# A change to a kernel

A Trainium2 kernel in Tile. Each change is traced through the code before it is run; then its result is given, and at the end why.

## The inputs

From the reference program:

~~~python
D_MODEL = 1024
BATCH = 1
SEQ = 512
DEPTH = 1
SB_HEADS = 8
SB_HEAD_DIM = 64
SB_WIDTH = SB_HEADS * SB_HEAD_DIM
SB_BLOCK = 128
POOL_WINDOWS = (2, 4, 8, 16)
POOL_GROUPS = 4
POOL_GROUP_DIM = 64
POOL_WIDTH = POOL_GROUPS * POOL_GROUP_DIM
GM_GROUPS = 4
GM_GROUP_DIM = 64
GM_WIDTH = GM_GROUPS * GM_GROUP_DIM
GM_CHUNK = 128
N_BRANCH = 3
D_FF = 4 * D_MODEL
RMS_EPS = 1e-6
IN_SIZES = (SB_WIDTH, SB_WIDTH, SB_WIDTH, POOL_WIDTH, GM_WIDTH, GM_WIDTH, N_BRANCH * D_MODEL)
D_IN = sum(IN_SIZES)
IN_SPLITS = tuple(int(s) for s in np.cumsum(IN_SIZES)[:-1])
kernel_name = "hybrid_stickbreak_pool_gmlp_block"
_drawn_inputs = setup_inputs
def setup_inputs(seed: int = 0) -> dict:
    key = jax.random.key(seed)
    ks = jax.random.split(key, 18)
    def nrm(k, shape, scale):
        return jax.random.normal(k, shape, jnp.float32) * scale
    def gain(k, shape):
        return 1.0 + 0.05 * jax.random.normal(k, shape, jnp.float32)
    return {
        "x": nrm(ks[0], (BATCH, SEQ, D_MODEL), 1.0),
        "w_in": nrm(ks[1], (DEPTH, D_MODEL, D_IN), D_MODEL ** -0.5),
        "w_pool": nrm(ks[2], (DEPTH, POOL_GROUPS, POOL_GROUP_DIM, POOL_GROUP_DIM), POOL_GROUP_DIM ** -0.5),
        "pool_scale": gain(ks[3], (DEPTH, POOL_WIDTH)),
        "gm_gain": gain(ks[4], (DEPTH, GM_WIDTH)),
        "w_spatial": nrm(ks[5], (DEPTH, GM_GROUPS, GM_CHUNK, GM_CHUNK), GM_CHUNK ** -0.5),
        "b_spatial": gain(ks[6], (DEPTH, GM_GROUPS, GM_CHUNK)),
        "w_br_sb": nrm(ks[7], (DEPTH, SB_WIDTH, D_MODEL), SB_WIDTH ** -0.5),
        "w_br_pool": nrm(ks[8], (DEPTH, POOL_WIDTH, D_MODEL), POOL_WIDTH ** -0.5),
        "w_br_gm": nrm(ks[9], (DEPTH, GM_WIDTH, D_MODEL), GM_WIDTH ** -0.5),
        "w_out": nrm(ks[10], (DEPTH, D_MODEL, D_MODEL), D_MODEL ** -0.5),
        "g_mix_pre": gain(ks[11], (DEPTH, D_MODEL)),
        "g_mix_post": gain(ks[12], (DEPTH, D_MODEL)),
        "g_ff_pre": gain(ks[13], (DEPTH, D_MODEL)),
        "g_ff_post": gain(ks[14], (DEPTH, D_MODEL)),
        "w_ff_in": nrm(ks[15], (DEPTH, D_MODEL, D_FF), D_MODEL ** -0.5),
        "w_ff_out": nrm(ks[16], (DEPTH, D_FF, D_MODEL), D_FF ** -0.5),
    }
def setup_inputs(seed=0):
    import zlib
    import numpy as np
    out = dict(_drawn_inputs(seed))
    spreads = {}
    factors = {'gm_gain': 4.758, 'b_spatial': 3.078}
    for name, (base, spread) in spreads.items():
        noise = np.random.default_rng([zlib.crc32(name.encode()), seed]).standard_normal(out[name].shape)
        drawn = base * np.exp(spread * noise) if base else spread * noise
        out[name] = __import__('jax').numpy.asarray(drawn.astype(out[name].dtype))
    for name, factor in factors.items():
        out[name] = (out[name] * factor).astype(out[name].dtype)
    return out
~~~

## The kernel

This version passes the check below.

~~~python
from contextlib import ExitStack
from itertools import chain
import concourse.bass as bass
import concourse.tile as tile
from concourse import mybir
from concourse._compat import with_exitstack
from concourse.masks import make_identity
F32 = mybir.dt.float32
F32R = mybir.dt.float32r
BF16 = mybir.dt.bfloat16
I32 = mybir.dt.int32
AF = mybir.ActivationFunctionType
ALU = mybir.AluOpType
PSUM = bass.MemoryType.PSUM
P = 128
T = 512
D = 1024
NT = T // P
KD = D // P
HEADS = 8
DH = 64
FF = 4096
EPS = 1e-6
GELU_C = 0.044715
GELU_S = 1.5957691216057308
C_Q, C_K, C_V, C_P, C_U, C_GV, C_G = 0, 512, 1024, 1536, 1792, 2048, 2304
CHUNK = 1024
AHEAD = 3
RAW, HL = 3, 6
FILLS = (2, 1, 2, 6)
WARM = 13
V_ORDER = [("x", 0), ("w",), (0, 0), ("x", 1), ("w",), (0, 1), (1, 0), (1, 1), ("w",), (0, 2), (1, 2),
           ("x", 2), (2, 0), (2, 1), (2, 2), ("w",), (0, 3), (1, 3), (2, 3), ("x", 3), (3, 0), (3, 1),
           (3, 2), (3, 3)]
@with_exitstack
def trunk_layer(ctx: ExitStack, tc: tile.TileContext, x, w_in, w_pool, pool_scale, gm_gain,
                w_spatial, b_spatial, w_br_sb, w_br_pool, w_br_gm, w_out, g_mix_pre,
                g_mix_post, g_ff_pre, g_ff_post, w_ff_in, w_ff_out, out):
    nc = tc.nc
    x2 = x[0]
    o2 = out[0]
    cst = ctx.enter_context(tc.tile_pool(name="cst", bufs=1))
    wp = ctx.enter_context(tc.tile_pool(name="wp", bufs=1))
    sb = ctx.enter_context(tc.tile_pool(name="sb", bufs=1))
    sm = ctx.enter_context(tc.tile_pool(name="sm", bufs=4))
    RINGS = {"main": 18, "out": 16, "tmp": 12, "nb": 2, "be": 2, "a": 4}
    def slot(ring, name, dt=F32):
        return sb.tile([P, T], dt, name=name, tag=ring, bufs=RINGS[ring])
    w_in_k = w_in[0].rearrange("(k p) n -> p k n", p=P)
    w_out_k = w_out[0].rearrange("(k p) n -> p k n", p=P)
    ff_in_k = w_ff_in[0].rearrange("(k p) n -> p k n", p=P)
    ff_out_k = w_ff_out[0].rearrange("(k p) n -> p k n", p=P)
    br_sb_k = w_br_sb[0].rearrange("(k p) n -> p k n", p=P)
    br_pool_k = w_br_pool[0].rearrange("(k p) n -> p k n", p=P)
    br_gm_k = w_br_gm[0].rearrange("(k p) n -> p k n", p=P)
    plan = []
    def plan_cols(w, c0, n=256):
        first = len(plan)
        for k in range(0, w.shape[1], CHUNK // n):
            plan.append([w[:, k:k + CHUNK // n, c0:c0 + n]])
        return range(first, len(plan))
    use = {}
    use["v"] = plan_cols(w_in_k, C_V, 512)
    def plan_qk(hp):
        first = len(plan)
        for w0 in (C_Q, C_K):
            plan.append([w_in_k[:, :, w0 + hp * P:w0 + hp * P + P]])
        return range(first, len(plan))
    use["qk0"] = plan_qk(0)
    use["qk1"] = plan_qk(1)
    use["u"] = plan_cols(w_in_k, C_U)
    use["qk2"] = plan_qk(2)
    use["gv"] = plan_cols(w_in_k, C_GV)
    use["qk3"] = plan_qk(3)
    use["p"] = plan_cols(w_in_k, C_P)
    PARTS = 2
    def plan_part(dd):
        for b in (1, 2):
            use["g", b, dd] = plan_cols(w_in_k, C_G + b * D + dd * 256)
        use["br", dd] = range(len(plan), len(plan) + 1)
        plan.append([br_pool_k[:, :, dd * 256:dd * 256 + 256],
                     br_gm_k[:, :, dd * 256:dd * 256 + 256]])
    for dd in range(PARTS):
        plan_part(dd)
    for dd in range(KD // 2):
        if dd >= PARTS:
            plan_part(dd)
        use["g", 0, dd] = plan_cols(w_in_k, C_G + dd * 256)
        use["sb", dd] = range(len(plan), len(plan) + 1)
        plan.append([br_sb_k[:, :, dd * 256:dd * 256 + 256]])
    for hf in range(2):
        use["wo", hf] = plan_cols(w_out_k, hf * 512, 512)
    NB = 4
    FT = FF // P // NB
    for b in range(NB):
        for f in range(0, FT, 2):
            use["f1", b, f] = plan_cols(ff_in_k, (b * FT + f) * P)
        for hf in range(2):
            use["f2", b, hf] = plan_cols(ff_out_k[:, b * FT:(b + 1) * FT, :], hf * 512, 512)
    loaded, made = [], []
    def load_chunk():
        raw = wp.tile([P, CHUNK], F32, name="raw", bufs=RAW)
        at = 0
        for v in plan[len(loaded)]:
            _, a, b = v.shape
            nc.sync.dma_start(raw[:, at:at + a * b].rearrange("p (a b) -> p a b", a=a), v)
            at += a * b
        loaded.append(raw)
    def split_chunk():
        if len(loaded) == len(made):
            load_chunk()
        raw = loaded[len(made)]
        hi = wp.tile([P, CHUNK], F32R, name="whi", bufs=HL)
        lo = wp.tile([P, CHUNK], F32R, name="wlo", bufs=HL)
        nc.scalar.copy(hi, raw)
        nc.vector.tensor_sub(lo, raw, hi.bitcast(F32))
        at = 0
        outs = []
        for v in plan[len(made)]:
            _, a, b = v.shape
            outs.append(tuple(t[:, at:at + a * b].rearrange("p (a b) -> p a b", a=a)
                              for t in (hi, lo)))
            at += a * b
        made.append(outs)
    def weights(key):
        r = use[key]
        while len(made) < min(len(plan), r.stop + AHEAD):
            split_chunk()
        return [made[i] for i in r]
    def by_k(chunks):
        return [(h[:, k, :], l[:, k, :]) for (h, l), in chunks for k in range(h.shape[1])]
    def split(src, hi, lo, scale=None):
        if scale is None:
            nc.scalar.copy(hi, src)
            nc.vector.tensor_sub(lo, src, hi.bitcast(F32))
        else:
            nc.scalar.activation(hi, src, AF.Copy, scale=scale)
            nc.vector.scalar_tensor_tensor(lo, src, scale, hi.bitcast(F32), ALU.mult,
                                           ALU.subtract)
    def mm3(ps, left, right, first, last):
        (lh, ll), (rh, rl) = left, right
        nc.tensor.matmul(ps, lhsT=lh, rhs=rh, start=first, stop=False)
        nc.tensor.matmul(ps, lhsT=lh, rhs=rl, start=False, stop=False)
        nc.tensor.matmul(ps, lhsT=ll, rhs=rh, start=False, stop=last)
    def cut(pair, s):
        return pair[0][:, s], pair[1][:, s]
    def rstd(ssq, n, name):
        v = sm.tile([P, 1], F32, name=name + "v")
        nc.vector.tensor_scalar(v, ssq, 1.0 / n, EPS, ALU.mult, ALU.add)
        r = sm.tile([P, 1], F32, name=name + "r")
        nc.gpsimd.tensor_tensor(r, v, mhalf, ALU.pow)
        return r
    def rstd2(two, name):
        s = sm.tile([P, 1], F32, name=name + "s")
        nc.vector.tensor_add(s, two[:, 0:1], two[:, 1:2])
        return rstd(s, D, name)
    def square_sum(src, acc):
        nc.scalar.activation(slot("tmp", "junk"), src, AF.Square, accum_out=acc)
    def norm(xt, gain):
        two = sm.tile([P, 2], F32, name="n2")
        for g in range(2):
            square_sum(xt[g], two[:, g:g + 1])
        r = rstd2(two, "n")
        hn = []
        for g in range(2):
            hn.append(slot("tmp", "hn"))
            nc.vector.scalar_tensor_tensor(hn[g], xt[g], r, gain[g], ALU.mult, ALU.mult)
        return hn
    def transpose_to(hn, hT, t, banks):
        for g in range(2):
            pt = banks(g).rearrange("p (j t) -> p j t", j=4)
            for j in range(4):
                nc.tensor.transpose(pt[:, j, :], hn[g][:, j * P:(j + 1) * P], ident)
            ks, ts_ = slice(4 * g, 4 * g + 4), slice(t * P, (t + 1) * P)
            split(pt, hT[0][:, ks, ts_], hT[1][:, ks, ts_])
    def load_x(t, ring):
        xt = [slot(ring, "xt") for _ in range(2)]
        for g in range(2):
            nc.sync.dma_start(xt[g], x2[t * P:(t + 1) * P, g * T:(g + 1) * T])
        return xt
    def bcast_row(src, tiles):
        for g, t in enumerate(tiles):
            n = t.shape[1]
            nc.sync.dma_start(
                t, src[g * n:(g + 1) * n].rearrange("(o n) -> o n", o=1).broadcast_to([P, n]))
        return tiles
    psum = ctx.enter_context(tc.tile_pool(name="psum", bufs=1, space=PSUM))
    def bank(tag, name, dt=F32):
        return psum.tile([P, T], dt, name=name, tag=tag,
                         bufs={"mm": 3, "z": 2, "tr": 2, "av": 1}[tag])
    xts = [None] * NT
    xts[0] = load_x(0, "out")
    gpre = bcast_row(g_mix_pre[0], [slot("nb", "gpre") for _ in range(2)])
    load_chunk()
    xts[1] = load_x(1, "out")
    load_chunk()
    load_chunk()
    xts[2] = load_x(2, "out")
    load_chunk()
    xts[3] = load_x(3, "out")
    warm = slot("a", "warm").bitcast(BF16)[:, :T]
    nc.vector.memset(warm, 0.0)
    wps = bank("av", "warm")
    for _ in range(WARM):
        nc.tensor.matmul(wps, lhsT=warm[:, :P], rhs=warm, start=True, stop=True)
    ident = cst.tile([P, P], F32, name="ident")
    make_identity(nc, ident)
    mhalf = cst.tile([P, 1], F32, name="mhalf")
    nc.gpsimd.memset(mhalf, -0.5)
    zeros = cst.tile([P, 1], F32, name="zeros")
    nc.gpsimd.memset(zeros, 0.0)
    def act_pair():
        return tuple(sb.tile([P, KD, T], F32R, name=f"hT{n}", tag=f"hT{n}", bufs=1)
                     for n in range(2))
    if True:
        hT = act_pair()
        def h_at(k, ts_=slice(0, T)):
            return hT[0][:, k, ts_], hT[1][:, k, ts_]
        vT = [None] * NT
        psv = [None] * NT
        def v_part(t, c):
            if c == 0:
                psv[t] = bank("mm", "psv")
            wk = by_k([made[c]])
            for j, w in enumerate(wk):
                k = c * len(wk) + j
                mm3(psv[t], h_at(k, slice(t * P, (t + 1) * P)), w, k == 0, k == KD - 1)
            if c == len(use["v"]) - 1:
                vT[t] = [slot("main", "v", F32R).rearrange("p (h a d) -> p h a d", h=4, a=2)
                         for _ in range(2)]
                for g in range(2):
                    split(psv[t][:, g * 256:(g + 1) * 256].rearrange("p (h d) -> p h d", h=4),
                          vT[t][g][:, :, 0, :], vT[t][g][:, :, 1, :])
        def norm_tile(t):
            transpose_to(norm(xts[t], gpre), hT, t, lambda g: bank("z", "trx"))
        for step in V_ORDER:
            if step[0] == "x":
                norm_tile(step[1])
            elif step[0] == "w":
                split_chunk()
            else:
                v_part(*step)
        def proj(wk, c):
            ps = bank("mm", "psc")
            for k in range(KD):
                mm3(ps, cut(wk[k], slice(c, c + P)), h_at(k), k == 0, k == KD - 1)
                yield
            return ps
        oT = [None] * 4
        qk = [None] * 4
        HALF = (slice(0, DH), slice(DH, P))
        def qk_pair(hp):
            cq, ck = weights(f"qk{hp}")
            up, dn = HALF
            ps = yield from proj(by_k([cq]), 0)
            xq = [slot("main", "xq", F32R) for _ in range(2)]
            ql = slot("tmp", "ql", F32R)
            nc.scalar.copy(xq[0], ps)
            nc.vector.tensor_sub(ql, ps, xq[0].bitcast(F32))
            nc.scalar.copy(xq[1][dn, :], ps[dn, :])
            nc.scalar.copy(xq[0][dn, :], ql[up, :])
            nc.scalar.copy(xq[1][up, :], ql[dn, :])
            ps = yield from proj(by_k([ck]), 0)
            kh = [slot("main", "kh", F32R) for _ in range(2)]
            kl = slot("main", "kl", F32R)
            nc.scalar.copy(kh[0], ps)
            nc.vector.tensor_sub(kl, ps, kh[0].bitcast(F32))
            nc.scalar.copy(kh[1][up, :], ps[dn, :])
            nc.scalar.copy(kh[1][dn, :], ps[dn, :])
            nc.scalar.copy(kh[0][dn, :], ps[up, :])
            qk[hp] = xq, kh, kl
        def stick_scores(hp, i):
            xq, kh, kl = qk[hp]
            n = (i + 1) * P
            tsl = slice(i * P, n)
            zs = [bank("z", "z") for _ in range(2)]
            for j in range(2):
                nc.tensor.matmul(zs[j][:, :n], lhsT=xq[j][:, tsl], rhs=kh[j][:, :n], start=True,
                                 stop=False)
            for j in range(2):
                nc.tensor.matmul(zs[j][:, :n], lhsT=xq[j][HALF[j], tsl], rhs=kl[HALF[j], :n],
                                 start=False, stop=True)
            res = []
            for j in range(2):
                nb, be = slot("nb", "nb"), slot("be", "be")
                nc.scalar.activation(nb[:, :n], zs[j][:, :n], AF.Sigmoid, scale=-0.125)
                nc.scalar.activation(be[:, :n], zs[j][:, :n], AF.Sigmoid, scale=0.125)
                for tile_, fill in ((nb, 1.0), (be, 0.0)):
                    nc.gpsimd.affine_select(tile_[:, n - P:n], tile_[:, n - P:n], [[-1, P]],
                                            ALU.is_ge, fill, base=-1, channel_multiplier=1)
                nc.vector.tensor_tensor_scan(nb[:, :n][:, ::-1], nb[:, :n][:, ::-1],
                                             zeros.broadcast_to([P, n]), 1.0, ALU.mult, ALU.add)
                nc.vector.tensor_mul(be[:, :n - 1], be[:, :n - 1], nb[:, 1:n])
                res.append(be)
            return res
        def stick_transpose(i, be):
            pt = bank("tr", "pt").rearrange("p (s t) -> p s t", s=NT)
            for s in range(i + 1):
                nc.tensor.transpose(pt[:, s, :], be[:, s * P:(s + 1) * P], ident)
            parts = []
            for s0 in range(0, i + 1, 2):
                s1 = min(s0 + 2, i + 1)
                a = slot("a", "a", F32R).rearrange("p (s a t) -> p s a t", s=2, a=2)
                split(pt[:, s0:s1, :], a[:, :s1 - s0, 0, :], a[:, :s1 - s0, 1, :])
                parts.append(a)
            return parts
        def stick_values(hp, i, parts, of):
            av = bank("av", "av").rearrange("p (j a t) -> p j a t", j=2, a=2)
            for j in range(2):
                hd = 2 * hp + j
                for s in range(i + 1):
                    vv = vT[s][hd // 4][:, hd % 4, :, :].rearrange("p a d -> p (a d)")
                    nc.tensor.matmul(av[:, j, :, :], lhsT=vv, rhs=parts[j][s // 2][:, s % 2, :, :],
                                     start=s == 0, stop=s == i)
            low = slot("tmp", "low")[:DH, :2 * P].rearrange("p (j t) -> p j t", j=2)
            nc.scalar.copy(low, av[DH:P, :, 0, :])
            nc.vector.tensor_add(low, av[0:DH, :, 0, :], low)
            for j in range(2):
                nc.vector.tensor_add(of[HALF[j], i * P:(i + 1) * P], av[0:DH, j, 1, :],
                                     low[:, j, :])
        def attention(fill):
            units = [(hp, i) for hp in range(4) for i in range(NT)]
            be = parts = of = None
            for u in range(len(units) + 1):
                if u:
                    hp0, i0 = units[u - 1]
                    parts = []
                    for j in range(2):
                        parts.append(stick_transpose(i0, be[j]))
                        fill(FILLS[j])
                if u < len(units):
                    hp, i = units[u]
                    while qk[hp] is None:
                        fill(1)
                    be = stick_scores(hp, i)
                fill(FILLS[2])
                if u:
                    if i0 == 0:
                        of = slot("tmp", "of")
                    stick_values(hp0, i0, parts, of)
                    if i0 == NT - 1:
                        oT[hp0] = slot("out", "oh", F32R), slot("out", "ol", F32R)
                        split(of, *oT[hp0])
                fill(FILLS[3])
        wsr = slot("tmp", "wsr").rearrange("p (g t) -> p g t", g=4)
        nc.sync.dma_start(wsr, w_spatial[0].rearrange("g t p -> t g p"))
        bsp = cst.tile([P, 2, P], F32, name="bsp")
        for g in range(4):
            nc.sync.dma_start(bsp[(g % 2) * DH:(g % 2) * DH + DH, g // 2, :],
                              b_spatial[0, g:g + 1, :].broadcast_to([DH, P]))
        gmg, = bcast_row(gm_gain[0], [cst.tile([P, 256], F32, name="gmg")])
        wsp = slot("out", "wsh", F32R), slot("out", "wsl", F32R)
        def spatial_weights():
            pw = bank("tr", "pw").rearrange("p (g t) -> p g t", g=4)
            for g in range(4):
                nc.tensor.transpose(pw[:, g, :], wsr[:, g, :], ident)
            wsf = slot("tmp", "wsf")
            nc.scalar.copy(wsf, pw.rearrange("p g t -> p (g t)"))
            nc.gpsimd.affine_select(wsf.rearrange("p (g t) -> p g t", g=4),
                                    wsf.rearrange("p (g t) -> p g t", g=4), [[0, 4], [1, P]],
                                    ALU.is_ge, 0.0, base=0, channel_multiplier=-1)
            split(wsf, *wsp)
        def gelu(dst, ps):
            q, s = slot("tmp", "ge0"), slot("tmp", "ge1")
            nc.scalar.activation(q, ps, AF.Square, scale=GELU_C ** 0.5)
            nc.vector.scalar_tensor_tensor(q, q, 1.0, ps, ALU.add, ALU.mult)
            nc.scalar.activation(s, q, AF.Sigmoid, scale=GELU_S)
            nc.vector.tensor_mul(dst, s, ps)
        gu = [None] * 2
        gm = [None] * 2
        vn = [None] * 2
        def gating_u():
            wk = by_k(weights("u"))
            for a in range(2):
                ps = yield from proj(wk, a * P)
                gu[a] = slot("tmp", "gu")
                gelu(gu[a], ps)
        def gating_v():
            wk = by_k(weights("gv"))
            for b in range(2):
                ps = bank("mm", "psgv")
                for c in range(2):
                    t = 2 * b + c
                    for k in range(KD):
                        mm3(ps[:, c * 256:(c + 1) * 256], h_at(k, slice(t * P, (t + 1) * P)),
                            wk[k], k == 0, k == KD - 1)
                        if k % 2:
                            yield
                gv = slot("tmp", "gv")
                gelu(gv, ps)
                for c in range(2):
                    cs = slice(c * 256, (c + 1) * 256)
                    ssq = sm.tile([P, 1], F32, name="gssq")
                    nc.scalar.activation(slot("tmp", "junk")[:, :256], gv[:, cs], AF.Square,
                                         accum_out=ssq)
                    r = rstd(ssq, 256, "g")
                    nc.vector.scalar_tensor_tensor(gv[:, cs], gv[:, cs], r, gmg, ALU.mult,
                                                   ALU.mult)
                vn[b] = slot("out", "vnh", F32R), slot("out", "vnl", F32R)
                split(gv, *vn[b])
        def gating_mix():
            for a in range(2):
                og = slot("tmp", "og")
                for b in range(2):
                    ps = bank("mm", "pmix")
                    for c in range(2):
                        cs = slice(c * 256 + a * P, c * 256 + a * P + P)
                        mm3(ps[:, c * 256:(c + 1) * 256], cut(vn[b], cs),
                            cut(wsp, slice(a * 256, (a + 1) * 256)), True, True)
                    yield
                    pv = ps.rearrange("p (c g t) -> p c g t", c=2, g=2)
                    for j in range(2):
                        rs = slice(j * DH, (j + 1) * DH)
                        nc.vector.tensor_add(
                            og[rs, b * 256:(b + 1) * 256].rearrange("p (c t) -> p c t", c=2),
                            pv[rs, :, j, :], bsp[rs, a:a + 1, :].broadcast_to([DH, 2, P]))
                nc.vector.tensor_mul(og, og, gu[a])
                gm[a] = slot("out", "gmh", F32R), slot("out", "gml", F32R)
                split(og, *gm[a])
        pool = [None] * 2
        wpb = slot("a", "wpb")[:, :2 * P].rearrange("p (a d) -> p a d", a=2)
        wph = cst.tile([P, 2, P], F32R, name="wph")
        wpl = cst.tile([P, 2, P], F32R, name="wpl")
        psc = cst.tile([P, 2], F32, name="psc")
        inv = cst.tile([P, 2, 16], F32, name="inv")
        nc.gpsimd.memset(wpb, 0.0)
        for g in range(4):
            rs = slice((g % 2) * DH, (g % 2) * DH + DH)
            nc.sync.dma_start(wpb[rs, g // 2, rs], w_pool[0, g])
        nc.sync.dma_start(psc, pool_scale[0].rearrange("(a p o) -> p a o", p=P, o=1))
        def pool_constants():
            cnt_i = cst.tile([P, 16], I32, name="cnt_i")
            nc.gpsimd.iota(cnt_i, [[1, 16]], base=1, channel_multiplier=0)
            for g in range(4):
                rs = slice((g % 2) * DH, (g % 2) * DH + DH)
                nc.vector.tensor_scalar(inv[rs, g // 2, :], cnt_i[rs, :], float(2 << g), None,
                                        ALU.min)
            nc.vector.reciprocal(inv, inv)
            split(wpb, wph, wpl)
        pooled_p = [None] * 2
        def pooling():
            wk = by_k(weights("p"))
            for a in range(2):
                tok = slot("tmp", "tok")
                ps = yield from proj(wk, a * P)
                nc.scalar.copy(tok, ps)
                def shifted_add(src, step, rows):
                    dst = slot("tmp", "win")
                    nc.vector.tensor_add(dst[rows, step:], src[rows, step:], src[rows, :-step])
                    nc.vector.tensor_copy(dst[rows, :step], src[rows, :step])
                    if rows.start:
                        nc.vector.tensor_copy(dst[:rows.start, :], src[:rows.start, :])
                    return dst
                every, upper = slice(0, P), slice(DH, P)
                cur = tok
                for step, rows in (((1, every), (2, every), (4, every), (8, upper)) if a else
                                   ((1, every), (2, upper))):
                    cur = shifted_add(cur, step, rows)
                pooled = slot("tmp", "pooled")
                for j in range(2):
                    rs = slice(j * DH, (j + 1) * DH)
                    nc.vector.scalar_tensor_tensor(pooled[rs, :], cur[rs, :],
                                                   1.0 / float(2 << (2 * a + j)), tok[rs, :],
                                                   ALU.mult, ALU.subtract)
                first = sm.tile([P, 16], F32, name="first")
                nc.vector.tensor_mul(first, cur[:, :16], inv[:, a, :])
                nc.vector.tensor_sub(pooled[:, :16], first, tok[:, :16])
                pooled_p[a] = slot("tmp", "ph", F32R), slot("tmp", "pl", F32R)
                split(pooled, *pooled_p[a])
        def pool_mix():
            for a in range(2):
                mx = bank("mm", "psm")
                mm3(mx, (wph[:, a, :], wpl[:, a, :]), pooled_p[a], True, True)
                yield
                pool[a] = slot("out", "plh", F32R), slot("out", "pll", F32R)
                split(mx, *pool[a], scale=psc[:, a:a + 1])
        accs = [None] * KD
        mT = [None] * KD
        def gate(b, dd):
            wk = by_k(weights(("g", b, dd)))
            res = []
            for e in range(2):
                ps = yield from proj(wk, e * P)
                sg = slot("tmp", "sg")
                nc.scalar.activation(sg, ps, AF.Sigmoid)
                res.append(sg)
            return res
        def branch(w, e, rhs, sg):
            ps = bank("mm", "psb")
            for k in range(len(rhs)):
                mm3(ps, cut((w[0][:, k, :], w[1][:, k, :]), slice(e * P, (e + 1) * P)), rhs[k],
                    k == 0, k == len(rhs) - 1)
                yield
            nc.vector.tensor_mul(sg, ps, sg)
        def merge_two(dd):
            s1 = yield from gate(1, dd)
            if dd == 0:
                yield from pool_mix()
            s2 = yield from gate(2, dd)
            (bp, bg), = weights(("br", dd))
            for e in range(2):
                yield from branch(bp, e, pool, s1[e])
                yield from branch(bg, e, gm, s2[e])
                nc.vector.tensor_add(s1[e], s1[e], s2[e])
                accs[2 * dd + e] = s1[e]
        def merge_attention(dd):
            s0 = yield from gate(0, dd)
            (bs,), = weights(("sb", dd))
            for e in range(2):
                d = 2 * dd + e
                yield from branch(bs, e, oT, s0[e])
                nc.vector.tensor_add(s0[e], accs[d], s0[e])
                mT[d] = slot("main", "mh", F32R), slot("main", "ml", F32R)
                split(s0[e], *mT[d])
        def run(work):
            for _ in work:
                pass
        work = chain(qk_pair(1), gating_u(), qk_pair(2), gating_v(), qk_pair(3), gating_mix(), pooling(),
                     *[merge_two(dd) for dd in range(PARTS)])
        def fill(n):
            for _ in range(n):
                next(work, None)
        run(qk_pair(0))
        spatial_weights()
        pool_constants()
        attention(fill)
        run(work)
        for dd in range(KD // 2):
            if dd >= PARTS:
                run(merge_two(dd))
            run(merge_attention(dd))
    x1 = [load_x(t, "out") for t in range(NT)]
    gpost = bcast_row(g_mix_post[0], [slot("nb", "gpost") for _ in range(2)])
    gfpre = bcast_row(g_ff_pre[0], [slot("be", "gfpre") for _ in range(2)])
    gfpost = bcast_row(g_ff_post[0], [slot("a", "gfpost") for _ in range(2)])
    SETS = {"mm": ("mm", "mm", "mm", "av"), "acc": ("z", "z", "tr", "tr")}
    def bank4(which, i, name):
        return bank(SETS[which][i % 4], name)
    def token_gemm(lhs, key, which, done, by_token, between=None):
        wk = by_k(weights(key))
        n = len(wk)
        ps = [None] * NT
        step = n if by_token else CHUNK // 512
        for k0 in range(0, n, step):
            for t in range(NT):
                if k0 == 0:
                    ps[t] = bank4(which, t, "acc")
                ts_ = slice(t * P, (t + 1) * P)
                for k in range(k0, k0 + step):
                    mm3(ps[t], cut(lhs[k], ts_), wk[k], k == 0, k == n - 1)
                    if between and k == n // 2 - 1:
                        between(t)
                if k0 + step == n:
                    done(t, ps[t])
    h2 = act_pair()
    def finish_token(t, two, yg):
        r = rstd2(two, "p")
        for g in range(2):
            nc.vector.scalar_tensor_tensor(x1[t][g], yg[g], r, x1[t][g], ALU.mult, ALU.add)
    ygs = [[None, None] for _ in range(NT)]
    hns = [None] * NT
    twos = [cst.tile([P, 2], F32, name=f"two{t}") for t in range(NT)]
    def out_done(hf):
        def done(t, ps):
            square_sum(ps, twos[t][:, hf:hf + 1])
            ygs[t][hf] = slot("out", "yg")
            nc.vector.tensor_mul(ygs[t][hf], ps, gpost[hf])
            if hf and t != 2:
                settle(t)
        return done
    def settle(t):
        finish_token(t, twos[t], ygs[t])
        hns[t] = norm(x1[t], gfpre)
    def turn(t):
        transpose_to(hns[t], h2, t, lambda g: bank4("acc", 2 * t + g, "trx"))
    def turn_before(t):
        if t >= 2:
            turn(t - 2)
        if t == 3:
            settle(2)
    token_gemm(mT, ("wo", 0), "acc", out_done(0), False)
    token_gemm(mT, ("wo", 1), "mm", out_done(1), True, turn_before)
    def ff_in(ps, wk, e, ts_):
        for k in range(KD):
            mm3(ps[:, ts_], cut(wk[k], slice(e * P, (e + 1) * P)),
                (h2[0][:, k, ts_], h2[1][:, k, ts_]), k == 0, k == KD - 1)
    def ff_act(ps):
        rl = slot("tmp", "rl")
        nc.scalar.activation(rl, ps, AF.Relu)
        nc.vector.tensor_mul(rl, rl, rl)
        a = slot("main", "ah", F32R), slot("main", "al", F32R)
        split(rl, *a)
        return a
    ys = [[None, None] for _ in range(NT)]
    for b in range(NB):
        aT = []
        first = 0
        if b == 0:
            first = 4
            halves = slice(0, T // 2), slice(T // 2, T)
            wks = [by_k(weights(("f1", b, f))) for f in (0, 2)]
            pss = [bank4("mm", f, "psf") for f in range(first)]
            for f in range(first):
                ff_in(pss[f], wks[f // 2], f % 2, halves[0])
                if f % 2:
                    turn(2 + f // 2)
            for f in range(first):
                ff_in(pss[f], wks[f // 2], f % 2, halves[1])
                aT.append(ff_act(pss[f]))
        for f in range(first, FT):
            if f % 2 == 0:
                wk = by_k(weights(("f1", b, f)))
            ps = bank4("mm", f, "psf")
            ff_in(ps, wk, f % 2, slice(0, T))
            aT.append(ff_act(ps))
        def ff_done(hf, b=b):
            def done(t, ps):
                if b == 0:
                    ys[t][hf] = slot("out", "ys")
                    nc.scalar.copy(ys[t][hf], ps)
                else:
                    nc.vector.tensor_add(ys[t][hf], ps, ys[t][hf])
                if b == NB - 1:
                    square_sum(ys[t][hf], twos[t][:, hf:hf + 1])
                    nc.vector.tensor_mul(ys[t][hf], ys[t][hf], gfpost[hf])
                    if hf:
                        finish_token(t, twos[t], ys[t])
                        for g in range(2):
                            nc.sync.dma_start(o2[t * P:(t + 1) * P, g * T:(g + 1) * T], x1[t][g])
            return done
        for hf in range(2):
            token_gemm(aT, ("f2", b, hf), ("acc", "mm")[hf], ff_done(hf), b == NB - 1 and hf == 1)
_INS = ["x", "w_in", "w_pool", "pool_scale", "gm_gain", "w_spatial", "b_spatial", "w_br_sb",
        "w_br_pool", "w_br_gm", "w_out", "g_mix_pre", "g_mix_post", "g_ff_pre", "g_ff_post",
        "w_ff_in", "w_ff_out"]
_OUTS = [((1, 512, 1024), "float32")]
def kernel(**inputs):
    import numpy as _np
    import concourse.bacc as _bacc
    import concourse.tile as _tile
    from concourse import mybir as _mybir
    from concourse.bass_utils import run_bass_kernel_spmd as _run
    nc = _bacc.Bacc("TRN2", target_bir_lowering=False, num_devices=1)
    arrays, args = {}, []
    for name in _INS:
        a = _np.ascontiguousarray(inputs[name])
        arrays[f"in_{name}_dram"] = a
        args.append(nc.dram_tensor(f"in_{name}_dram", a.shape, _mybir.dt.from_np(a.dtype),
                                   kind="ExternalInput").ap())
    for i, (shape, dtype) in enumerate(_OUTS):
        dt = _mybir.dt.from_np(_np.dtype(dtype))
        args.append(nc.dram_tensor(f"out_{i}_dram", shape, dt, kind="ExternalOutput").ap())
    with _tile.TileContext(nc, schedule_with_timeline_sim=True) as tc:
        trunk_layer(tc, *args)
    r = _run(nc, [arrays], core_ids=[0])
    return r.results[0]["out_0_dram"]
~~~

## The check

Each version is built for the chip and then run in the instruction-level simulator with its race detector on. The run must end, and the outputs must be finite and agree with the reference within bounds. A version can fail by a data race, a semaphore race, a deadlock, NaN or inf, wrong values, a read of memory that it has not written, or a refusal by the build. The simulator fills memory that was never written with NaN and refuses most reads of bytes that still belong to an earlier tile. Tile gives a tile its slot at its first write; tiles of one tag take their slots in the order in which the code first writes them, while other ready work may be reordered; a deadlock over slots is found when the kernel is built.

## Change 1, to the kernel above

~~~diff
--- before.py
+++ after.py
@@ -650,7 +650,7 @@
     for i, (shape, dtype) in enumerate(_OUTS):
         dt = _mybir.dt.from_np(_np.dtype(dtype))
         args.append(nc.dram_tensor(f"out_{i}_dram", shape, dt, kind="ExternalOutput").ap())
-    with _tile.TileContext(nc, schedule_with_timeline_sim=True) as tc:
+    with _tile.TileContext(nc, linearize=True) as tc:
         trunk_layer(tc, *args)
     r = _run(nc, [arrays], core_ids=[0])
     return r.results[0]["out_0_dram"]
~~~

### Trace

1. The diff has one hunk, in `kernel`. `tile.TileContext(nc, schedule_with_timeline_sim=True)` becomes `TileContext(nc, linearize=True)`. No tile, tag, `bufs` count, shape, index, bank or operand in `trunk_layer` changes. What changes is how the traced instructions are ordered: the simulated-timeline schedule goes, and the name of the new option asks for one line in code order.

2. Data values first. Could the arithmetic change? The matmuls keep their `start`/`stop` flags and their order. In `gating_v`, the second group in a bank (`c == 1`) starts after the first group has ended. Dependencies are still tracked per access, so a different order of independent work gives the same numbers. Nothing here points to F or E.

3. What does code order demand of slots? A tile takes a slot at its first write, and the slot comes free only after every accessor of the earlier tile. In a linear order, when all n slots of a tag are held, the last access of one of the tiles holding them must come in the code before the next tile's first write. If all of those last accesses stand later in the code, only reordering can free a slot. Each ring is checked for this.

4. Ring `raw`: `RAW, HL = 3, 6` and `wp.tile([P, CHUNK], F32, name="raw", bufs=RAW)`, so three slots. The prologue runs `load_chunk()` once after `gpre`, twice after `xts[1]`, and once after `xts[2]`, which makes four calls. Each call writes through `nc.sync.dma_start(raw[:, at:at + a * b]...)`. Loads 0, 1 and 2 take slots 0, 1 and 2. Load 3 is the fourth tile and needs the slot of raw 0.

5. Who reads raw 0? Only `split_chunk`, through `nc.scalar.copy(hi, raw)` and `nc.vector.tensor_sub(lo, raw, hi.bitcast(F32))`. Its first call is the first `("w",)` in `V_ORDER`, after `norm_tile(0)`. Is there an earlier call between the loads? The lines between load 2 and load 3 are only `xts[2] = load_x(2, "out")`. After load 3 come `xts[3]`, the warm matmuls, `ident`, `mhalf` and `zeros`, then the loop. No earlier reader exists.

6. In a free schedule, load 3 waits for a slot while `norm_tile(0)` and the first split are taken ahead of it. The split frees raw 0 and load 3 proceeds, so the passing code relies on reordering. In a line, load 3 stands before the split: the load waits for the release of raw 0, the release waits for the split's two reads, and the split waits its turn behind the load. This is a cycle on the first trip.

7. Later `raw` trips: when `len(loaded) == len(made)`, `split_chunk` loads and splits at once. The first four splits use the preloaded chunks, and the fifth loads chunk 4 after chunk 1 has been read. These trips close in code order; only the prologue does not.

8. Ring `out`, 16 slots: eight x tiles, then `wsh`, `wsl`, and later the four `vn` and the `oT`, `gm` and `pool` tiles. The x readers all lie in `V_ORDER`, before those writes. At the tail, `x1` takes 8 and `yg` 8, exactly 16, once the attention operands are past their reads.

9. Rings `nb`, `be` and `a`: `gpre` is last read in `norm_tile(3)`, before the first `nb` write. `stick_transpose` reads both `be` tiles before `stick_scores` writes the next two. The `a` tiles number at most four per unit and `stick_values` reads them before the next unit; `warm` and `wpb` are read out before attention. Tag `hT0` has one slot, and `h2` is first written by `turn`, after all h readers.

10. PSUM: `z` has two banks, both read by the sigmoids before the next pair; `av` and `tr` are evacuated within each call. Across generator interleaving, `mm` holds only the open projection. These close in order.

11. The weighing: the one fault is the fourth `raw` load ahead of the first split. It depends on no timing or value, only on strict code order, and slot cycles are found at the build, before any race or value check. The remaining doubt is whether `linearize` holds strict code order through slot allocation, which no printed line defines. The forecast is a deadlock over the `raw` slots at build time.

Verdict before the run: it deadlocks (chance of passing: 8 in 100).

### Result

The version deadlocked.

~~~text
DeadlockException: Deadlock detected!
Tile raw_92 (needed by I-93, InstDMACopy from kernel.py::106) is waiting for a slot of tag 'raw' (without tag= or offset=, a tile's tag is its name) of pool 'wp' (bufs=3); all of that tag's slots are held by raw_78, raw_84, raw_86.
If the tiles on a line above must be live at the same time, raise bufs= for their tag or give some of them another tag.
  line 653, in kernel: with _tile.TileContext(nc, linearize=True) as tc:
~~~

## Why change 1 failed

Another version passed the same check. Against the failing version (the hunks that bear on the fault; 13 others are left out):

~~~diff
--- before.py
+++ after.py
@@ -107,8 +106,6 @@
             at += a * b
         loaded.append(raw)
     def split_chunk():
-        if len(loaded) == len(made):
-            load_chunk()
         raw = loaded[len(made)]
         hi = wp.tile([P, CHUNK], F32R, name="whi", bufs=HL)
         lo = wp.tile([P, CHUNK], F32R, name="wlo", bufs=HL)
@@ -122,13 +119,22 @@
                               for t in (hi, lo)))
             at += a * b
         made.append(outs)
-    def weights(key):
-        r = use[key]
-        while len(made) < min(len(plan), r.stop + AHEAD):
-            split_chunk()
-        return [made[i] for i in r]
-    def by_k(chunks):
-        return [(h[:, k, :], l[:, k, :]) for (h, l), in chunks for k in range(h.shape[1])]
+        if len(loaded) < len(plan):
+            load_chunk()
+    class Weights:
+        def __init__(self, key, part=0, keep=True):
+            self.chunks, self.part, self.keep = use[key], part, keep
+            self.tiles = [(i, k) for i in self.chunks
+                          for k in range(plan[i][part].shape[1])]
+        def __len__(self):
+            return len(self.tiles)
+        def __getitem__(self, k):
+            i, j = self.tiles[k]
+            live = self.chunks.start if self.keep else i
+            while len(made) < min(len(plan), i + 1 + AHEAD, live + HL):
+                split_chunk()
+            h, l = made[i][self.part]
+            return h[:, j, :], l[:, j, :]
     def split(src, hi, lo, scale=None):
         if scale is None:
             nc.scalar.copy(hi, src)
@@ -188,16 +194,16 @@
     def bank(tag, name, dt=F32):
         return psum.tile([P, T], dt, name=name, tag=tag,
                          bufs={"mm": 3, "z": 2, "tr": 2, "av": 1}[tag])
-    xts = [None] * NT
-    xts[0] = load_x(0, "out")
+    xts = [load_x(0, "out")]
     gpre = bcast_row(g_mix_pre[0], [slot("nb", "gpre") for _ in range(2)])
     load_chunk()
-    xts[1] = load_x(1, "out")
+    xts.append(load_x(1, "out"))
     load_chunk()
     load_chunk()
-    xts[2] = load_x(2, "out")
-    load_chunk()
-    xts[3] = load_x(3, "out")
+    xts.append(load_x(2, "out"))
+    if RAW > 3:
+        load_chunk()
+    xts.append(load_x(3, "out"))
     warm = slot("a", "warm").bitcast(BF16)[:, :T]
     nc.vector.memset(warm, 0.0)
     wps = bank("av", "warm")
@@ -650,7 +653,7 @@
     for i, (shape, dtype) in enumerate(_OUTS):
         dt = _mybir.dt.from_np(_np.dtype(dtype))
         args.append(nc.dram_tensor(f"out_{i}_dram", shape, dt, kind="ExternalOutput").ap())
-    with _tile.TileContext(nc, linearize=True) as tc:
+    with _tile.TileContext(nc, schedule_with_timeline_sim=True) as tc:
         trunk_layer(tc, *args)
     r = _run(nc, [arrays], core_ids=[0])
     return r.results[0]["out_0_dram"]
~~~

`RAW` is 3, yet the prologue calls `load_chunk()` four times before any `split_chunk()`. The three earlier raw tiles hold every slot. The message shows this: `raw_92`, needed by I-93, an InstDMACopy, waits while `raw_78`, `raw_84` and `raw_86` hold the tag `raw`. The only readers of a raw tile are `nc.scalar.copy(hi, raw)` and the `tensor_sub` after it, and the first split stands later in the code, at the first `("w",)` of `V_ORDER`. Under `linearize=True` the fourth load cannot be passed by that split, so the slot it needs is never released.

The deciding rule is from the code and the message: in strict code order, when all n slots of a tag are held, the next tile needs the last access of one of the tiles holding them to come first in the code. The passing kernel has the same four loads. There `schedule_with_timeline_sim=True` let ready work, including the first split, go ahead of the waiting load.

The repair restores that option. It also guards the fourth load with `if RAW > 3:`, which is false if `RAW` is still 3 (the printed hunks do not touch that line), and moves each later `load_chunk()` to the end of `split_chunk`, after the raw tile's readers. The guard removes the cycle itself, so this is a cure; the move only supplies the later loads, whose trips already closed in code order. Whether the restructured loads would also pass under `linearize=True` is not run.

On a chip. The build stops while the instructions are being ordered, so no program exists and nothing reaches a chip.

The trace in hindsight. Steps 4 to 6 decided it, and the cause is the right one: three slots, a fourth load, the first reader later.

Step 3 is false: "Each ring is checked for this". The tags `whi`, `wlo`, `main`, and `tmp` never are. Step 11 is false: "the one fault". For `("wo", 0)`, `weights` splits up to `r.stop + AHEAD`, so 4 + 3 = 7 chunks from its start, before the first matmul reads any, against `HL` = 6. The two `f1` keys in block 0 reach 4 + 3 = 7 too. In strict code order these would also block; not run. For `("wo", 0)` the passing version bounds this chunk by chunk with `i + 1 + AHEAD`.

The result settles step 11's doubt: `linearize` holds code order through slot allocation.

To carry over. When a change makes Tile keep code order, count for each tag, prefetch rings of split weights included, how many tiles, the new one included, are first written and still have their last access to come in the code at each first write, and compare that with `bufs`.
